# A change to a kernel

A Trainium2 kernel in Tile for eight cores. Each change is traced through the code before it is run; then its result is given, and at the end why.

## The inputs

From the reference program:

~~~python
D_MODEL = 1024
BATCH = 1
SEQ = 512
DEPTH = 1
CHUNK = 64
N_META = 16
D_CONV = D_MODEL // 4
CONV_WIDTH = 31
N_Q_HEADS = 8
N_KV_HEADS = 2
HEAD_DIM = 64
D_ATTN = N_Q_HEADS * HEAD_DIM
D_KV = N_KV_HEADS * HEAD_DIM
WINDOW = 128
N_PREV_CHUNKS = WINDOW // CHUNK - 1
N_HGRN_HEADS = 4
HGRN_DIM = 64
D_HGRN = N_HGRN_HEADS * HGRN_DIM
D_MIX = D_CONV + D_ATTN + D_HGRN
IN_SPLITS = (2 * D_CONV, D_ATTN, D_KV, D_KV, D_HGRN, D_HGRN, D_HGRN, D_HGRN)
D_IN_PROJ = 2 * D_CONV + D_ATTN + 2 * D_KV + 4 * D_HGRN
N_GROUPS = 4
EXPERTS_PER_GROUP = 8
N_EXPERTS = N_GROUPS * EXPERTS_PER_GROUP
TOP_K = 2
D_EXPERT = D_MODEL // 4
EPS = 1e-6
kernel_name = "hymba_chunked_conv_swa_hgrn2_hmoe"
_drawn_inputs = setup_float32
def setup_float32(seed: int = 0) -> dict:
    key = jax.random.key(0)
    ks = jax.random.split(key, 24)
    def n(k, shape, scale):
        return scale * jax.random.normal(k, shape, jnp.float32)
    return {
        "x": n(ks[0], (BATCH, SEQ, D_MODEL), 1.0),
        "meta_tokens": n(ks[1], (N_META, D_MODEL), 1.0),
        "mix_norm": 1.0 + n(ks[2], (DEPTH, D_MODEL), 0.02),
        "w_in": n(ks[3], (DEPTH, D_MODEL, D_IN_PROJ), D_MODEL ** -0.5),
        "conv_dw_w": n(ks[4], (DEPTH, CONV_WIDTH, D_CONV), CONV_WIDTH ** -0.5),
        "conv_dw_b": n(ks[5], (DEPTH, D_CONV), 0.02),
        "conv_ln_g": 1.0 + n(ks[6], (DEPTH, D_CONV), 0.02),
        "conv_ln_b": n(ks[7], (DEPTH, D_CONV), 0.02),
        "attn_sinks": n(ks[8], (DEPTH, N_Q_HEADS), 0.5),
        "hgrn_lb_logits": n(ks[9], (DEPTH, D_HGRN), 0.5),
        "hgrn_norm_g": 1.0 + n(ks[10], (DEPTH, D_HGRN), 0.02),
        "w_out": n(ks[11], (DEPTH, D_MIX, D_MODEL), D_MIX ** -0.5),
        "ffn_norm": 1.0 + n(ks[12], (DEPTH, D_MODEL), 0.02),
        "w_router_group": n(ks[13], (DEPTH, D_MODEL, N_GROUPS), D_MODEL ** -0.5),
        "b_router_group": n(ks[14], (DEPTH, N_GROUPS), 0.01),
        "w_router_expert": n(ks[15], (DEPTH, D_MODEL, N_EXPERTS), D_MODEL ** -0.5),
        "b_router_expert": n(ks[16], (DEPTH, N_EXPERTS), 0.01),
        "w_exp_gate": n(ks[17], (DEPTH, N_EXPERTS, D_MODEL, D_EXPERT), D_MODEL ** -0.5),
        "w_exp_up": n(ks[18], (DEPTH, N_EXPERTS, D_MODEL, D_EXPERT), D_MODEL ** -0.5),
        "w_exp_down": n(ks[19], (DEPTH, N_EXPERTS, D_EXPERT, D_MODEL), D_EXPERT ** -0.5),
        "final_norm": 1.0 + n(ks[20], (D_MODEL,), 0.02),
    }
def setup_float32(seed=0):
    import zlib
    import numpy as np
    out = dict(_drawn_inputs(seed))
    spreads = {}
    factors = {'conv_ln_g': 9.369,
     'conv_ln_b': 3.949,
     'attn_sinks': 15.319,
     'hgrn_norm_g': 11.845,
     'b_router_group': 11.442,
     'b_router_expert': 12.745,
     'final_norm': 8.67,
     'ffn_norm': 2.673}
    for name, (base, spread) in spreads.items():
        noise = np.random.default_rng([zlib.crc32(name.encode()), seed]).standard_normal(out[name].shape)
        drawn = base * np.exp(spread * noise) if base else spread * noise
        out[name] = __import__('jax').numpy.asarray(drawn.astype(out[name].dtype))
    for name, factor in factors.items():
        out[name] = (out[name] * factor).astype(out[name].dtype)
    return out
def setup_inputs():
    return {k: jnp.asarray(v).astype(jnp.bfloat16) for k, v in setup_float32(0).items()}
~~~

## The kernel

This version passes the check below. Parts that the changes do not touch are left out, as marked.

~~~python
import numpy as np
import ml_dtypes
import concourse.tile as tile
import concourse.bass as bass
from concourse import mybir
BF = mybir.dt.bfloat16
F32 = mybir.dt.float32
F16 = mybir.dt.float16
I32 = mybir.dt.int32
U8 = mybir.dt.uint8
ALU = mybir.AluOpType
AF = mybir.ActivationFunctionType
AX = mybir.AxisListType
ET = mybir.EngineType
COMPUTE = {ET.PE, ET.DVE, ET.Activation, ET.Pool}
G8 = [list(range(8))]
EPS = 1e-6
C = 96
DBG = None
def input_shard_spec():
    return {}
def _consts():
    bf = ml_dtypes.bfloat16
    r = np.arange(128)
    ident = np.eye(128)
    iota1 = np.tile(np.arange(1, C + 1)[None], (128, 1))
    lt = (r[:, None] < r[None, :])
    i4 = np.tile(np.eye(32), (4, 1))
# ... lines 29 to 56 left out
def kernel(tc, ins, outs):
# ... lines 58 to 63 left out
    V, S, P, T = nc.vector, nc.scalar, nc.gpsimd, nc.tensor
    def dbg(name, ap):
        if DBG is not None:
            DBG(nc, name, ap)
    with tc.sbuf_pool(name="sb", bufs=1) as sb, tc.psum_pool(name="ps", bufs=1) as pp:
        shared = {"X": "s1", "fin0": "s1", "fin1": "s3", "xTb": "s1", "part": "s2", "whi": "s2", "XgT": "s3", "xt": "s3", "Yg": "s4", "wt": "s4", "Z0": "s5", "wlo": "s5",
                  "tg": "s6", "dist": "s6", "sgl": "s7", "sm": "s7", "jk": "s9", "sqj": "s9", "ovf": "wo", "wo": "wo"}
        def st(shape, dt, name):
            return sb.tile(shape, dt, name=name, tag=shared.get(name, name))
        def pb(name, n=512, dt=F32):
            return pp.tile([128, n], dt, name=name, tag="b", bufs=4)
        def ph(name):
            return pp.tile([128, 2, 512], F32, name=name, tag="h", bufs=2)
# ... lines 77 to 81 left out
        D_ = nc.sync.dma_start
# ... lines 83 to 86 left out
        S.dma_start(out=xt[0:16, 4, :], in_=ins["meta_tokens"][:, :])
        NCB = 128 * 3 + 32 + C + 64
        cb = st([128, NCB], BF, "cb")
        D_(out=cb[:], in_=cb_d[:, :])
        ident, lt, pqb, i4 = cb[:, 0:128], cb[:, 128:256], cb[:, 256:384], cb[:, 384:416]
        iota1 = cb[:, 416:416 + C]
# ... lines 93 to 99 left out
        def ldw(col0, n, start):
            D_(out=wt[:, :, col0:col0 + n], in_=w_in[0, :, bass.ds(start, n)].rearrange("(k p) c -> p k c", p=128))
# ... lines 102 to 126 left out
        cvb = st([64, 3, 256], BF, "cvb")
# ... lines 128 to 137 left out
        wgu = st([128, 4, 8, 512], BF, "wgu")
        wdn = st([128, 4, 2, 1024], BF, "wdn")
        def load_expert(g, after=None):
            if after is not None:
                P.tensor_copy(wgu[0:1, g, 0, 0:1], after)
                P.tensor_copy(wgu[0:1, g, 0, 256:257], after)
                P.tensor_copy(wdn[0:1, g, 0, 0:1], after)
            D_(out=wgu[:, g, :, 0:256], in_=ins["w_exp_gate"][0, bass.ds(pid + 8 * g, 1), :, :].rearrange("e (k p) f -> p (e k) f", p=128))
            D_(out=wgu[:, g, :, 256:512], in_=ins["w_exp_up"][0, bass.ds(pid + 8 * g, 1), :, :].rearrange("e (k p) f -> p (e k) f", p=128))
            D_(out=wdn[:, g], in_=ins["w_exp_down"][0, bass.ds(pid + 8 * g, 1), :, :].rearrange("e (k p) f -> p (e k) f", p=128))
# ... lines 148 to 166 left out
        negh = st([128, 5], F32, "negh")
# ... lines 168 to 179 left out
        D = st([128, 4, 32], F32, "D")
# ... lines 181 to 209 left out
        for a in (0, 1, 2, 3, 4):
            M = 128 if a < 4 else 16
# ... lines 212 to 219 left out
        def scale_w(c0, c1, l1, eng):
            for k in range(8):
                if eng is V:
                    V.tensor_scalar(whi[:, k, c0:c1], wt[:, k, c0:c1], gmix[:, k:k + 1], None, ALU.mult)
                else:
                    S.activation(whi[:, k, c0:c1], wt[:, k, c0:c1], AF.Copy, scale=gmix[:, k:k + 1])
            for k in range(8):
                V.scalar_tensor_tensor(wlo[:, k, c0:l1], wt[:, k, c0:l1], gmix[:, k:k + 1], whi[:, k, c0:l1], ALU.mult, ALU.subtract)
# ... lines 228 to 296 left out
        def small_level(li, kt, qt):
            pl = ph("pl")
            for H in range(2):
                hs = slice(64 * H, 64 * H + 64)
                for b2 in range(2):
                    for i in range(4):
                        c = b2 * 128 + i * 32
                        T.matmul(pl[32 * i:32 * i + 32, H, b2 * 32:b2 * 32 + 32], kt[hs, c:c + 32], qt[hs, c:c + 32], start=True, stop=True, tile_position=(64 * H, 32 * i))
            return lambda: V.copy_predicated(D[:].rearrange("p (h b) t -> p h (b t)", h=2), masks[:, li, :].rearrange("p (h t) -> p h t", h=2), pl[:, :, 0:64])
        def split(hi_, lo_, src):
            S.copy(hi_, src)
            V.tensor_sub(lo_, src, hi_)
# ... lines 309 to 315 left out
        Q, K = Qs[0][:], kk[:, 16:272]
        m, li = 1, 0
        while m <= 128:
# ... lines 319 to 322 left out
                    def diag():
                        for i in range(4):
                            bl = slice(32 * i, 32 * i + 32)
                            S.copy(ATh[bl, :, bl], D[bl, :, :])
                            P.tensor_sub(ATl[bl, :, bl], D[bl, :, :], ATh[bl, :, bl])
# ... lines 328 to 342 left out
                def store(m=m, pl=pl):
                    if m == 32:
                        for i in (0, 2):
                            r_, c_ = slice(32 * i, 32 * i + 32), slice(32 * i + 32, 32 * i + 64)
                            split(ATh[r_, :, c_].rearrange("p (h b) t -> p h b t", h=2), ATl[r_, :, c_].rearrange("p (h b) t -> p h b t", h=2),
                                  pl[r_, :, 0:64].rearrange("p h (b t) -> p h b t", b=2))
                    elif m == 64:
                        split(ATh[0:64, :, 64:128].rearrange("p (h b) t -> p h b t", h=2), ATl[0:64, :, 64:128].rearrange("p (h b) t -> p h b t", h=2),
                              pl[0:64, :, 0:128].rearrange("p h (b t) -> p h b t", b=2))
                    else:
                        split(E128[0][:], E128[1][:], pl[:, :, 0:128])
# ... lines 354 to 356 left out
            def vw(ap):
                return ap.rearrange("p (n h m) -> p n h m", h=2, m=m)
# ... lines 359 to 363 left out
            Q, K = Qn, Kn
# ... lines 365 to 405 left out
        V.tensor_sub(wrl[:], wrf[:], wrh[:])
        crecv = st([64, 8, 32], F32, "crecv")
        Ya = st([128, 4, 64], F16, "Ya")
        Yh = st([128, 4, 64], BF, "Yh")
        mixers = tc.collective(replica_groups=G8, shared_outs=[crecv[:], Ya[:], Yh[:]], sems=3)
        cc = mixers.__enter__()
        hC = st([128, 272], F32, "hC")
        chl = st([128, 2, 272], BF, "chl")
        for H in range(2):
            c0 = 0 if H == 0 else 16
            rows = slice(64 * H + 32, 64 * H + 64)
            S.activation(tC[rows, c0:], uC[64 * H:64 * H + 32, c0:], AF.Tanh)
            V.scalar_tensor_tensor(hC[rows, c0:], tC[rows, c0:], 1.0, uC[rows, c0:], ALU.add, ALU.mult)
            S.copy(chl[rows, 0, c0:], hC[rows, c0:])
            V.tensor_sub(chl[rows, 1, c0:], hC[rows, c0:], chl[rows, 0, c0:])
            for j in range(4):
                cp = (V.tensor_copy, V.tensor_copy, P.tensor_copy, S.copy)[j]
                d0 = (14 if H == 0 else 286) - j
                cp(Hs[32 * j:32 * j + 32, :, d0:d0 + 272 - c0], chl[rows, :, c0:])
        sk = st([128, 1], F32, "sk")
        V.tensor_copy(sk[:], sink_b[:])
        sink8 = st([128, 1], F32, "sink8")
        V.tensor_scalar(sink8[:], sk[:], 8.0, None, ALU.mult)
        S.activation(dist[:], dist[:], AF.Copy, scale=slope[:])
        pA = pb("pA")
        pAm = pb("pAm", 64)
        for k in range(8):
            T.matmul(pA[:], whi[:, k, 352:480], xTb[:, k, 16:528], start=(k == 0), stop=(k == 7))
        for k in range(8):
            T.matmul(pAm[:, 0:16], whi[:, k, 352:480], xTb[:, k, 0:16], start=(k == 0), stop=(k == 7))
        qa = st([64, 512], F16, "qa")
        ka = st([64, 528], F16, "ka")
        S.copy(qa[:], pA[0:64, :])
        V.tensor_mul(ka[:, 0:512], pA[64:128, :], rsF[64:128, 16:528])
        V.tensor_mul(ka[:, 512:528], pAm[64:128, 0:16], rsF[64:128, 0:16])
        cvf = st([64, 3, 256], F32, "cvf")
        P.tensor_copy(cvf[:, 0, :], cvb[:, 0, :])
        P.tensor_scalar(cvf[:, 1:3, :], cvb[:, 1:3, :], 0.5, None, ALU.mult)
        gg = st([128, 4, 32], F32, "gg")
        ug = st([128, 4, 32], F32, "ug")
        for a in (4, 0, 1, 2, 3):
            pv = pb("pv")
            M = 128 if a < 4 else 16
            c0 = 16 + a * 128 if a < 4 else 0
            for k in range(8):
                lv = xTb[:, k, c0:c0 + M]
                T.matmul(pv[0:M, 0:160], lv, whi[:, k, 192:352], start=(k == 0), stop=(k == 7), skip_group_check=True)
                if k < 7:
                    T.matmul(pv[0:M, 0:96], lv, wlo[:, k, 192:288], start=False, stop=False, skip_group_check=True)
                if k == 6:
                    T.matmul(pv[0:M, 0:96], xTb[:, 7, c0:c0 + M], wlo[:, 7, 192:288], start=False, stop=False, skip_group_check=True)
            S.activation(ivh[0:M, a, :], pv[0:M, 0:64], AF.Copy, scale=rst[0:M, a:a + 1])
            V.scalar_tensor_tensor(ivl[0:M, a, :], pv[0:M, 0:64], rst[0:M, a:a + 1], ivh[0:M, a, :], ALU.mult, ALU.subtract)
            S.activation(vb[0:M, a, :], pv[0:M, 96:160], AF.Copy, scale=rst[0:M, a:a + 1])
            if a < 4:
                S.activation(ug[:, a, :], pv[:, 64:96], AF.Copy, scale=rsth[:, a:a + 1])
        S.activation(gg[:], ug[:], AF.Tanh)
        V.scalar_tensor_tensor(gg[:], gg[:], 1.0, ug[:], ALU.add, ALU.mult)
        V.tensor_tensor(gg[:], gg[:], ngb[:].unsqueeze(1).to_broadcast([128, 4, 32]), ALU.mult)
        mx = st([128, 4], F32, "mx")
        sm = st([128, 4, 208], F32, "sm")
        for j in range(4):
            sp = pb("sp", 208)
# ... lines 469 to 472 left out
            T.matmul(sp[:, c0:192], qa[:, j * 128:(j + 1) * 128], ka[:, lo_k:128 * j + 128], start=True, stop=True)
            T.matmul(sp[:, 192:208], qa[:, j * 128:(j + 1) * 128], ka[:, 512:528], start=True, stop=True)
            V.scalar_tensor_tensor(sm[:, j, :], sp[:, 0:208], rst[:, j:j + 1], dist[:, j, :], ALU.mult, ALU.add)
            V.tensor_reduce(mx[:, j:j + 1], sm[:, j, :], AX.X, ALU.max)
            V.tensor_scalar(mx[:, j:j + 1], mx[:, j:j + 1], sink8[:], -0.125, ALU.max, ALU.mult)
        pr = st([128, 4, 208], F16, "pr")
        den = st([128, 4], F32, "den")
        esk = st([128, 4], F32, "esk")
        rden = st([128, 4], F32, "rden")
        pcv = pb("pcv")
        csend = st([128, 4, 32], F32, "csend")
        z = st([64, 256], F32, "z")
        bst = st([64, 6], F32, "bst")
        mv = st([64, 2], F32, "mv")
        rv = st([64, 1], F32, "rv")
        ez = st([64, 256], F32, "ez")
        zb = st([64, 2, 256], BF, "zb")
        Yc = st([128, 4, 64], BF, "Yc")
        osq = st([128, 256], F32, "osq")
# ... lines 492 to 496 left out
        asend = st([64, 512], F16, "asend")
        with tc.manual_schedule(engines=COMPUTE):
            for b in range(4):
                i = 0
                for h in range(2):
                    for m in range(8):
                        lv = Hs[:, h, 4 * m + 128 * b:4 * m + 128 * b + 128]
                        T.matmul(pcv[:, b * 32:b * 32 + 32], lv, cwd[:, m, :], start=(i == 0), stop=(i == 15))
                        i += 1
            for j in range(4):
                S.activation(pr[:, j, :], sm[:, j, :], AF.Exp, bias=mx[:, j:j + 1], scale=0.125, accum_out=den[:, j:j + 1])
            S.copy(csend[:].rearrange("p b c -> p (b c)"), pcv[:, 0:128])
            inc_c = cc.remote_dma_broadcast_einops(crecv[:], csend[:], remote_sem=cc.sems[0], rearrange="R (S p) b c -> S (b p) R c", sizes=dict(b=4))
            oh = pb("oh")
            for tb in range(4):
                sl = slice(tb * 64, tb * 64 + 64)
                ops = []
                def three(h_, l_, c_):
                    ops.extend([(h_, ivh[:, c_, :]), (h_, ivl[:, c_, :]), (l_, ivh[:, c_, :])])
                three(ATh[:, tb, :], ATl[:, tb, :], tb)
                three(EMh[:, tb * 128:(tb + 1) * 128], EMl[:, tb * 128:(tb + 1) * 128], 4)
                if tb % 2 == 1:
                    three(E128[0][:, tb // 2, :], E128[1][:, tb // 2, :], tb - 1)
                if tb >= 2:
                    for s in range(2):
                        three(E256[0][:, s, (tb - 2) * 128:(tb - 1) * 128], E256[1][:, s, (tb - 2) * 128:(tb - 1) * 128], s)
                for i, (l_, r_) in enumerate(ops):
                    T.matmul(oh[:, sl], l_, r_, start=(i == 0), stop=(i == len(ops) - 1))
            S.activation(osq[:], oh[:, 0:256], AF.Square)
            S.activation(esk[:], mx[:], AF.Exp, bias=sk[:])
            cc.wait_inc(cc.sems[0], inc_c, acquire=[crecv[:]])
            V.tensor_add(z[:], crecv[:].rearrange("p r c -> p (r c)"), cvf[:, 0, :])
            V.bn_stats(bst[:], z[:])
            V.bn_aggr(mv[:], bst[:])
            V.tensor_scalar(rv[:], mv[:, 1:2], EPS, None, ALU.add)
            P.tensor_tensor(rv[:], rv[:], negh[0:64, 0:1], ALU.pow)
            V.tensor_add(den[:], den[:], esk[:])
            V.reciprocal(rden[:], den[:])
            for j in range(4):
                if j < 2:
                    V.tensor_scalar(pr[:, j, :], pr[:, j, :], rden[:, j:j + 1], None, ALU.mult)
                else:
                    S.activation(pr[:, j, :], pr[:, j, :], AF.Copy, scale=rden[:, j:j + 1])
            V.tensor_reduce(hr[:], osq[:].rearrange("p (b e) -> p b e", b=4), AX.X, ALU.add)
            V.tensor_scalar(hr[:], hr[:], 1.0 / 64, EPS, ALU.mult, ALU.add)
            P.tensor_tensor(hr[:], hr[:], negh[:, 0:4], ALU.pow)
            pT = pb("pT", 512, F16)
            pT2 = pb("pT2", 512, F16)
            for j in range(4):
                T.transpose(pT[:, j * 128:(j + 1) * 128], pr[:, j, 64:192], identh)
            for j in range(1, 4):
                T.transpose(pT2[64:128, j * 128:(j + 1) * 128], pr[:, j, 0:64], identh, tile_position=(0, 64))
            for j in range(4):
                T.transpose(pT2[0:16, j * 128:(j + 1) * 128], pr[:, j, 192:208], identh, tile_position=(0, 0))
            S.copy(pTs[:], pT[:])
            V.tensor_scalar(z[:], z[:], mv[:, 0:1], rv[:], ALU.subtract, ALU.mult)
            V.tensor_mul(z[:], z[:], cvf[:, 1, :])
            V.tensor_add(z[:], z[:], cvf[:, 2, :])
            S.activation(ez[:], z[:], AF.Tanh)
            V.tensor_copy(pTp[64:128, 128:512], pT2[64:128, 128:512])
            V.tensor_copy(pTm[0:16, :], pT2[0:16, :])
# ... lines 558 to 565 left out
            V.tensor_tensor(yh[:], gg[:], oh[:, 0:256].rearrange("p (b e) -> p b e", b=4)[:, :, 0:32], ALU.mult)
            S.copy(yb[:, :, 0, :], yh[:])
            V.tensor_sub(yb[:, :, 1, :], yh[:], yb[:, :, 0, :])
            pyt = pb("pyt", 512, BF)
            for tb in range(4):
                T.transpose(pyt[0:64, tb * 128:(tb + 1) * 128], yb[:, tb].rearrange("p h e -> p (h e)"), ident)
            S.copy(asend[:].rearrange("c (s b p) -> c b s p", s=8, b=4), po[0:64, :].rearrange("c (b s p) -> c b s p", b=4, s=8))
            inc_a = cc.remote_dma_broadcast_einops(Ya[:], asend[:], remote_sem=cc.sems[1], rearrange="R (c p) (S t) -> S (R p) c t", sizes=dict(c=4, t=64))
            V.scalar_tensor_tensor(z[:], ez[:], 1.0, z[:], ALU.add, ALU.mult)
            V.tensor_copy(hsend[:].rearrange("c (s b p) -> c b s p", s=8, b=4), pyt[0:64, :].rearrange("c (b s p) -> c b s p", b=4, s=8))
            inc_h = cc.remote_dma_broadcast_einops(Yh[:], hsend[:], remote_sem=cc.sems[2], rearrange="R (c p) (S t) -> S (R p) c t", sizes=dict(c=4, t=64))
            S.copy(zb[:, 0, :], z[:])
            V.tensor_sub(zb[:, 1, :], z[:], zb[:, 0, :])
            pct = pb("pct", 256, BF)
            for h_ in range(2):
                for k in range(2):
                    T.transpose(pct[:, (h_ * 2 + k) * 64:(h_ * 2 + k + 1) * 64], zb[:, h_, k * 128:(k + 1) * 128], ident[0:64, 0:64])
            V.tensor_copy(Yc[:].rearrange("p c t -> p (c t)"), pct[:])
        dbg("asend", asend[:])
        dbg("yh", yh[:].rearrange("p b e -> p (b e)"))
        dbg("Yc", Yc[:].rearrange("p c t -> p (c t)"))
        cc.wait_inc(cc.sems[1], inc_a, acquire=[Ya[:]])
        cc.wait_inc(cc.sems[2], inc_h, acquire=[Yh[:]])
        mixers.__exit__(None, None, None)
        dbg("Yh", Yh[:].rearrange("p c t -> p (c t)"))
        dbg("Ya", Ya[:].rearrange("p c t -> p (c t)"))
        part = st([128, 4, 1024], BF, "part")
        P.memset(part[:], 0.0)
        thr = st([1, 5], F32, "thr")
        for i in range(5):
            P.memset(thr[:, i:i + 1], float(C * (i + 1)))
        load_expert(2, Yh[0:1, 0, 0:1])
        pw = pb("pw")
        kts = [(Yc[:, 0], 0), (Yc[:, 1], 1), (Yc[:, 2], 0), (Yc[:, 3], 1)] + [(Ya[:, c], 2 + c) for c in range(4)] + \
              [(Yh[:, 0], 6), (Yh[:, 1], 7), (Yh[:, 2], 6), (Yh[:, 3], 7)]
        for i, (yt, kr) in enumerate(kts):
            for j in range(2):
                for q_ in range(4):
                    T.matmul(pw[32 * q_:32 * q_ + 32, j * 256:(j + 1) * 256], yt[:, 32 * j:32 * j + 32], wo[:, kr, q_ * 256:(q_ + 1) * 256],
                             start=(i == 0 and j == 0), stop=(i == 11), tile_position=(0, 32 * q_), skip_group_check=True)
        h = st([128, 2, 256], F32, "h")
        jk = st([128, 256], F32, "jk")
        hh = st([128, 2, 256], BF, "hh")
        hl_ = st([128, 2, 256], BF, "hl_")
        sqs = st([128, 2], F32, "sqs")
        r2 = st([128, 3], F32, "r2")
        V.memset(r2[:], 1.0)
        hg = st([128, 2, 256], F32, "hg")
        xs = st([128, 2, 256], BF, "xs")
        X = st([128, 8, 512], BF, "X")
# ... lines 616 to 618 left out
        def rowscale(hp, name):
            s_ = st([128, 1], F32, "s_" + name)
            S.activation(jk[:], hp, AF.Square, accum_out=s_[:])
            pS = pb("ps_" + name, 64)
            T.matmul(pS[:, 0:1], pqf[:], s_[:], start=True, stop=True)
            r_ = st([128, 1], F32, "r_" + name)
            V.tensor_scalar(r_[:], pS[:, 0:1], 1.0 / 1024, EPS, ALU.mult, ALU.add)
            P.tensor_tensor(r_[:], r_[:], negh[:, 0:1], ALU.pow)
            return r_
        dispatch = tc.collective(replica_groups=G8, shared_outs=[X[:], cw8[:]], sems=2)
        cc = dispatch.__enter__()
        with tc.manual_schedule(engines=COMPUTE):
            for j in range(2):
                V.tensor_add(h[:, j, :], pw[:, j * 256:(j + 1) * 256], x_own[:, j, :])
                S.activation(jk[:], h[:, j, :], AF.Square, accum_out=sqs[:, j:j + 1])
            V.tensor_copy(hh[:], h[:])
            P.tensor_sub(hl_[:], h[:], hh[:])
            xtp = pb("xtp", 512, BF)
            for fb in range(2):
                for j in range(2):
                    T.transpose(xtp[:, (fb * 2 + j) * 128:(fb * 2 + j + 1) * 128], hh[:, j, fb * 128:(fb + 1) * 128], ident)
            pS = pb("pS", 64)
            T.matmul(pS[:, 0:2], pqf[:], sqs[:], start=True, stop=True)
            for j in range(2):
                T.matmul(pS[32 * j:32 * j + 32, 2:3], pqf[:, 0:32], sqs[:, j:j + 1], start=True, stop=True, tile_position=(0, 32 * j), skip_group_check=True)
            V.tensor_scalar(r2[:, 0:2], pS[:, 0:2], 1.0 / 1024, EPS, ALU.mult, ALU.add)
            V.tensor_scalar(r2[0:64, 2:3], pS[0:64, 2:3], 1.0 / 1024, EPS, ALU.mult, ALU.add)
            P.tensor_tensor(r2[:], r2[:], negh[:, 0:3], ALU.pow)
            for j in range(2):
                V.tensor_tensor(hg[:, j, :], h[:, j, :], gffn[:], ALU.mult)
            for fb in range(2):
                S.copy(xT[:, fb].rearrange("p q j t -> p j q t"), xtp[:, fb * 256:(fb + 1) * 256].rearrange("p (j q t) -> p j q t", j=2, q=4))
            xtl = pb("xtl", 512, BF)
            for fb in range(2):
                for j in range(2):
                    T.transpose(xtl[:, (fb * 2 + j) * 128:(fb * 2 + j + 1) * 128], hl_[:, j, fb * 128:(fb + 1) * 128], ident)
            for fb in range(2):
                S.copy(xT[:, 2 + fb].rearrange("p q j t -> p j q t"), xtl[:, fb * 256:(fb + 1) * 256].rearrange("p (j q t) -> p j q t", j=2, q=4))
            V.tensor_scalar(xs[:, 0, :], hg[:, 0, :], r2[:, 0:1], None, ALU.mult)
            S.activation(xs[:, 1, :], hg[:, 1, :], AF.Copy, scale=r2[:, 1:2])
            inc_x = cc.remote_dma_broadcast_einops(X[:], xs[:].rearrange("p j f -> p (j f)"), remote_sem=cc.sems[0], repeat="R (x p) f -> S (R p) x f", sizes=dict(x=8))
            prt = pb("prt", 64)
            i = 0
            for hl, wr_ in ((0, wrh), (0, wrl), (1, wrh)):
                for fb in range(2):
                    for q_ in range(4):
                        T.matmul(prt[0:64, 0:36], xT[:, 2 * hl + fb, q_].rearrange("p j t -> p (j t)"), wr_[:, q_ * 2 + fb, :], start=(i == 0), stop=(i == 23))
                        i += 1
            V.scalar_tensor_tensor(lg[:], prt[0:64, 0:36], r2[0:64, 2:3], rb_b[:], ALU.mult, ALU.add)
            wps2 = ph("wps2")
            for i in range(12):
                T.matmul(wps2[:, 0, :], ones_b[:], xs[:].rearrange("p j f -> p (j f)"), start=True, stop=True)
        dbg("h", h[:].rearrange("p j f -> p (j f)"))
        dbg("lg", lg[:])
        gmx = st([64, 1], F32, "gmx")
        V.tensor_reduce(gmx[:], lg[:, 0:4], AX.X, ALU.max)
        pen = st([64, 4], F32, "pen")
        V.tensor_scalar(pen[:], lg[:, 0:4], gmx[:], -1.0e30, ALU.is_lt, ALU.mult)
        ngm = st([64, 1], F32, "ngm")
        V.tensor_scalar(ngm[:], gmx[:], -1.0, None, ALU.mult)
        eg = st([64, 4], F32, "eg")
        gs = st([64, 1], F32, "gs")
        S.activation(eg[:], lg[:, 0:4], AF.Exp, bias=ngm[:], accum_out=gs[:])
        le = st([64, 32], F32, "le")
        V.tensor_tensor(le[:].rearrange("p (g e) -> p g e", g=4), lg[:, 4:36].rearrange("p (g e) -> p g e", g=4),
                        pen[:].unsqueeze(2).to_broadcast([64, 4, 8]), ALU.add)
        top = st([64, 8], F32, "top")
        V.max(top[:], le[:])
        nm1 = st([64, 1], F32, "nm1")
        V.tensor_scalar(nm1[:], top[:, 0:1], -1.0, None, ALU.mult)
        ee = st([64, 32], F32, "ee")
        S.activation(ee[:], le[:], AF.Exp, bias=nm1[:])
        e2 = st([64, 1], F32, "e2")
        S.activation(e2[:], top[:, 1:2], AF.Exp, bias=nm1[:])
        dn = st([64, 1], F32, "dn")
        V.scalar_tensor_tensor(dn[:], e2[:], 1.0, gs[:], ALU.add, ALU.mult)
        V.reciprocal(dn[:], dn[:])
        ms2 = st([64, 32], F32, "ms2")
# ... lines 697 to 702 left out
        cc.wait_inc(cc.sems[1], inc_w, acquire=[cw8[:]])
        dispatch.__exit__(None, None, None)
        load_expert(3, cw8[0:1, 0, 0:1])
        w = cw8[:].rearrange("p a (g c) -> p (a g) c", g=4)[:, :, bass.ds(vid, 1)].rearrange("p s o -> p (s o)")
        mk = st([128, 16], BF, "mk")
        V.tensor_scalar(mk[:], w, 0.0, None, ALU.is_gt)
        pc = pb("pc", 64)
        T.matmul(pc[:, 0:16], lt, mk[:], start=True, stop=False, skip_group_check=True)
# ... lines 711 to 716 left out
        pos = st([128, 16], F32, "pos")
        V.scalar_tensor_tensor(pos[:], pc[:, 0:16], 1.0, mk[:], ALU.add, ALU.mult)
        wtb = st([128, 4], BF, "wtb")
        with nc.allow_low_precision("one nonzero bf16 term"):
            V.tensor_reduce(wtb[:], w.rearrange("p (a g) -> p a g", g=4), AX.X, ALU.add)
        NS = 4 * C
# ... lines 723 to 728 left out
        tg = st([128, 4, 2 * C], F32, "tg")
        sgl = st([128, 4, 2 * C], F32, "sgl")
        flip = [0]
        pys = {}
        def evac(out, in_):
            flip[0] ^= 1
            (V.tensor_copy if flip[0] else S.copy)(out, in_)
        def gather(gp):
            for k in range(8):
                pg = pb("pg")
                for a in range(4):
                    lv = X[:, (k // 2) * 2 + a % 2, (a // 2) * 256 + (k % 2) * 128:(a // 2) * 256 + (k % 2) * 128 + 128]
                    T.matmul(pg[:, 0:2 * C], lv, sel[:, a, gp * 2 * C:(gp + 1) * 2 * C], start=(a == 0), stop=(a == 3))
                (S.copy if gp == 0 else evac)(XgT[:, k, gp * 2 * C:(gp + 1) * 2 * C], pg[:, 0:2 * C])
        def gate_up(g):
            pgu = pb("pgu")
            for ft in range(4):
                for k in range(8):
                    T.matmul(pgu[:, ft * C:(ft + 1) * C], wgu[:, g, k, ft * 128:(ft + 1) * 128], XgT[:, k, g * C:(g + 1) * C], start=(k == 0), stop=(k == 7))
            S.activation(tg[:, g], pgu[:, 0:2 * C], AF.Tanh, scale=0.5)
            V.scalar_tensor_tensor(sgl[:, g], tg[:, g], 1.0, pgu[:, 0:2 * C], ALU.add, ALU.mult)
            V.scalar_tensor_tensor(act[:, g].rearrange("p h s -> p (h s)"), sgl[:, g], 0.5, pgu[:, 2 * C:4 * C], ALU.mult, ALU.mult)
        def down(g):
            for n in range(2):
                for h2 in range(2):
                    for i in range(3):
                        u = 3 * g + i
                        if u % 4 == 0 and n == 0 and h2 == 0:
                            pys[u // 4] = ph("py")
                        c_ = 32 * (u % 4)
                        T.matmul(pys[u // 4][c_:c_ + 32, n, :], act[:, g, h2, 32 * i:32 * i + 32], wdn[:, g, h2, n * 512:(n + 1) * 512],
                                 start=(h2 == 0), stop=(h2 == 1), tile_position=(0, c_), skip_group_check=True)
        def down_out(g):
            (V.tensor_copy if g == 3 else S.copy)(Yg[:, g - 1, :].rearrange("p (n f) -> p n f", n=2), pys[g - 1][:])
        def combine():
            pws = pb("pws", 64)
            for i in range(3):
                for a in range(4):
                    T.matmul(pws[:, i:i + 1], sel[:, a, i * 128:(i + 1) * 128], wtb[:, a:a + 1], start=(a == 0), stop=(a == 3))
            V.tensor_copy(wsl[:], pws[:, 0:3])
            for i in range(3):
                pt = pb("pct2", 512, BF)
                for a in range(4):
                    T.transpose(pt[:, a * 128:(a + 1) * 128], sel[:, a, i * 128:(i + 1) * 128], ident)
                S.activation(cT[:, i].rearrange("p a t -> p (a t)"), pt[:], AF.Copy, scale=wsl[:, i:i + 1])
        for gp in range(2):
            for a in range(4):
                for g in (2 * gp, 2 * gp + 1):
                    V.tensor_scalar(sel[:, a, g * C:(g + 1) * C], iota1, pos[:, a * 4 + g:a * 4 + g + 1], None, ALU.is_equal)
        nx = st([1, 5], F32, "nx")
        nxc = st([1, 4, 5], F32, "nxc")
        V.tensor_tensor(nxc[:], pc[0:1, 16:20].unsqueeze(2).to_broadcast([1, 4, 5]), thr[:].unsqueeze(1).to_broadcast([1, 4, 5]), ALU.is_gt)
        V.tensor_reduce(nx[:, 0:4], nxc[:], AX.X, ALU.add)
        V.tensor_reduce(nx[:, 4:5], nx[:, 0:4], AX.X, ALU.add)
        nxi = st([1, 5], I32, "nxi")
        V.tensor_copy(nxi[:], nx[:])
        with tc.manual_schedule(engines={ET.PE}):
            gather(0)
            gate_up(0)
            gate_up(1)
            down(0)
            gather(1)
            n_all = nc.values_load(nxi[0:1, 4:5], min_val=0, max_val=5)
            down(1)
            down_out(1)
            combine()
            gate_up(2)
            gate_up(3)
            down(2)
        Z = [st([128, 2, 1024], BF, "Z%d" % j) for j in range(2)]
        with tc.If(n_all > 0):
            ovf = st([128, 8192], BF, "ovf")
            XgX = ovf[:, 0:8 * C].rearrange("p (k s) -> p k s", k=8)
            selX = ovf[:, 1024:1024 + 4 * C].rearrange("p (a s) -> p a s", a=4)
            YgX = ovf[0:C, 2048:3072]
            cTX = ovf[0:C, 3072:3584]
            actX = ovf[:, 4096:4096 + 2 * C]
            posx = st([128, 4, 1], F32, "posx")
            with tc.For_i(0, 4, 1) as g:
                n_g = nc.values_load(nxi[0:1, bass.ds(g, 1)], min_val=0, max_val=5)
                V.tensor_copy(posx[:], pos[:].rearrange("p (a g) -> p a g", g=4)[:, :, bass.ds(g, 1)])
                with tc.For_i(0, n_g, 1):
                    V.tensor_scalar(posx[:], posx[:], -float(C), None, ALU.add)
                    for a in range(4):
                        V.tensor_scalar(selX[:, a, :], iota1, posx[:, a, :], None, ALU.is_equal)
                    for k in range(8):
                        pg = pb("pgx")
                        for a in range(4):
                            lv = X[:, (k // 2) * 2 + a % 2, (a // 2) * 256 + (k % 2) * 128:(a // 2) * 256 + (k % 2) * 128 + 128]
                            T.matmul(pg[:, 0:C], lv, selX[:, a, :], start=(a == 0), stop=(a == 3))
                        evac(XgX[:, k, :], pg[:, 0:C])
                    pgu = pb("pgux")
                    for ft in range(4):
                        for k in range(8):
                            T.matmul(pgu[:, ft * C:(ft + 1) * C], wgu[:, bass.ds(g, 1), k, ft * 128:(ft + 1) * 128], XgX[:, k, :], start=(k == 0), stop=(k == 7))
                    S.activation(tg[:, 0], pgu[:, 0:2 * C], AF.Tanh, scale=0.5)
                    V.scalar_tensor_tensor(sgl[:, 0], tg[:, 0], 1.0, pgu[:, 0:2 * C], ALU.add, ALU.mult)
                    V.scalar_tensor_tensor(actX, sgl[:, 0], 0.5, pgu[:, 2 * C:4 * C], ALU.mult, ALU.mult)
                    pyx = ph("pyx")
                    for n in range(2):
                        for h2 in range(2):
                            T.matmul(pyx[0:C, n, :], actX[:, h2 * C:(h2 + 1) * C], wdn[:, bass.ds(g, 1), h2, n * 512:(n + 1) * 512], start=(h2 == 0), stop=(h2 == 1))
                    V.tensor_copy(YgX[:, 0:512], pyx[0:C, 0, :])
                    S.copy(YgX[:, 512:1024], pyx[0:C, 1, :])
                    pwx = pb("pwx", 64)
                    for a in range(4):
                        T.matmul(pwx[0:C, 0:1], selX[:, a, :], wtb[:, a:a + 1], start=(a == 0), stop=(a == 3))
                    wsx = st([128, 1], F32, "wsx")
                    V.tensor_copy(wsx[0:C], pwx[0:C, 0:1])
                    pt = pb("pctx", 512, BF)
                    for a in range(4):
                        T.transpose(pt[0:C, a * 128:(a + 1) * 128], selX[:, a, :], ident)
                    S.activation(cTX, pt[0:C, :], AF.Copy, scale=wsx[0:C])
                    for a in range(4):
                        for n in range(2):
                            px = pb("px")
                            T.matmul(px[:], cTX[:, a * 128:(a + 1) * 128], YgX[:, n * 512:(n + 1) * 512], start=True, stop=True)
                            pv_ = part[:, a, n * 512:(n + 1) * 512]
                            V.tensor_add(pv_, px[:], pv_)
        down_out(2)
        down(3)
        down_out(3)
        fin_ = [st([128, 8, 256], BF, "fin%d" % j) for j in range(2)]
        fin = [t_[:] for t_ in fin_]
        fo = [st([128, 256], BF, "fo%d" % j) for j in range(2)]
        h2_ = [st([128, 256], F32, "h2_%d" % j) for j in range(2)]
        def store(j):
            for a2 in range(2):
                (nc.sync if a2 == 0 else nc.scalar).dma_start(
                    out=outs[0][0].rearrange("(j a r) (q f) -> j a r q f", j=2, a=2, q=4)[j, a2],
                    in_=fin[j].rearrange("r (q a) f -> a r q f", a=2)[a2])
        with tc.collective(replica_groups=G8, shared_outs=[Z[0][:], Z[1][:], fin[0], fin[1]], sems=4) as cc:
            incs = []
            for j in range(2):
                quads = [(a, n, pb("pq2")) for a in (2 * j, 2 * j + 1) for n in range(2)]
                for a, n, pq2 in quads:
                    for i in range(3 if j else 2):
                        T.matmul(pq2[:], cT[:, i, a, :], Yg[:, i, n * 512:(n + 1) * 512], start=(i == 0), stop=(i == 2 and n == 0))
                    if n == 1:
                        T.matmul(pq2[:], ident, part[:, a, 512:1024], start=False, stop=(j == 1))
                for a, n, pq2 in quads:
                    if j == 0:
                        T.matmul(pq2[:], cT[:, 2, a, :], Yg[:, 2, n * 512:(n + 1) * 512], start=False, stop=True)
                    if n == 0:
                        V.tensor_add(part[:, a, 0:512], pq2[:], part[:, a, 0:512])
                    else:
                        S.copy(part[:, a, 512:1024], pq2[:])
                incs.append(cc.remote_dma_broadcast_einops(Z[j][:].rearrange("p a f -> p (a f)"), part[:, 2 * j:2 * j + 2, :].rearrange("p a f -> p (a f)"),
                                                           remote_sem=cc.sems[j], rearrange="R (S p) f -> S (R p) f"))
            incs2 = []
# ... lines 879 to 894 left out
~~~

## The check

Each version is built for the chip and then run in the instruction-level simulator with its race detector on. The run must end, and the outputs must be finite and agree with the reference within bounds. A version can fail by a data race, a semaphore race, a deadlock, NaN or inf, wrong values, a read of memory that it has not written, or a refusal by the build. The simulator fills memory that was never written with NaN and refuses most reads of bytes that still belong to an earlier tile. Tile gives a tile its slot at its first write; tiles of one tag take their slots in the order in which the code first writes them, while other ready work may be reordered; a deadlock over slots is found when the kernel is built. The race detector takes semaphore waits and drains, with what follows from them, as order. Queue order serves between TensorE's matmuls and transposes, except in the row-tile case below; on another engine it does not order a compute instruction's write after an earlier compute instruction's read, whatever the distance. It also counts as data races, when nothing orders them, two engines on one PSUM bank and 32-partition quadrant, reads included; two matmuls from different row tiles of one tiling mode into one bank and quadrant; and two Pool instructions in which different Q7 cores both read or both write the same 16 partitions, the cores being counted from each operand's start partition. A wait on an engine's compute instruction covers its earlier compute instructions. Most reads of SBUF or PSUM bytes last written under another tensor's name are refused, padding included.

## Change 1, to the kernel above

~~~diff
--- before.py
+++ after.py
@@ -439,8 +439,6 @@
         V.tensor_mul(ka[:, 0:512], pA[64:128, :], rsF[64:128, 16:528])
         V.tensor_mul(ka[:, 512:528], pAm[64:128, 0:16], rsF[64:128, 0:16])
         cvf = st([64, 3, 256], F32, "cvf")
-        P.tensor_copy(cvf[:, 0, :], cvb[:, 0, :])
-        P.tensor_scalar(cvf[:, 1:3, :], cvb[:, 1:3, :], 0.5, None, ALU.mult)
         gg = st([128, 4, 32], F32, "gg")
         ug = st([128, 4, 32], F32, "ug")
         for a in (4, 0, 1, 2, 3):
@@ -479,6 +477,8 @@
         den = st([128, 4], F32, "den")
         esk = st([128, 4], F32, "esk")
         rden = st([128, 4], F32, "rden")
+        P.tensor_copy(cvf[:, 0, :], cvb[:, 0, :])
+        P.tensor_scalar(cvf[:, 1:3, :], cvb[:, 1:3, :], 0.5, None, ALU.mult)
         pcv = pb("pcv")
         csend = st([128, 4, 32], F32, "csend")
         z = st([64, 256], F32, "z")
@@ -503,10 +503,12 @@
                         lv = Hs[:, h, 4 * m + 128 * b:4 * m + 128 * b + 128]
                         T.matmul(pcv[:, b * 32:b * 32 + 32], lv, cwd[:, m, :], start=(i == 0), stop=(i == 15))
                         i += 1
-            for j in range(4):
+            for j in range(2):
                 S.activation(pr[:, j, :], sm[:, j, :], AF.Exp, bias=mx[:, j:j + 1], scale=0.125, accum_out=den[:, j:j + 1])
             S.copy(csend[:].rearrange("p b c -> p (b c)"), pcv[:, 0:128])
             inc_c = cc.remote_dma_broadcast_einops(crecv[:], csend[:], remote_sem=cc.sems[0], rearrange="R (S p) b c -> S (b p) R c", sizes=dict(b=4))
+            for j in range(2, 4):
+                S.activation(pr[:, j, :], sm[:, j, :], AF.Exp, bias=mx[:, j:j + 1], scale=0.125, accum_out=den[:, j:j + 1])
             oh = pb("oh")
             for tb in range(4):
                 sl = slice(tb * 64, tb * 64 + 64)
@@ -525,11 +527,6 @@
             S.activation(osq[:], oh[:, 0:256], AF.Square)
             S.activation(esk[:], mx[:], AF.Exp, bias=sk[:])
             cc.wait_inc(cc.sems[0], inc_c, acquire=[crecv[:]])
-            V.tensor_add(z[:], crecv[:].rearrange("p r c -> p (r c)"), cvf[:, 0, :])
-            V.bn_stats(bst[:], z[:])
-            V.bn_aggr(mv[:], bst[:])
-            V.tensor_scalar(rv[:], mv[:, 1:2], EPS, None, ALU.add)
-            P.tensor_tensor(rv[:], rv[:], negh[0:64, 0:1], ALU.pow)
             V.tensor_add(den[:], den[:], esk[:])
             V.reciprocal(rden[:], den[:])
             for j in range(4):
@@ -537,6 +534,11 @@
                     V.tensor_scalar(pr[:, j, :], pr[:, j, :], rden[:, j:j + 1], None, ALU.mult)
                 else:
                     S.activation(pr[:, j, :], pr[:, j, :], AF.Copy, scale=rden[:, j:j + 1])
+            V.tensor_add(z[:], crecv[:].rearrange("p r c -> p (r c)"), cvf[:, 0, :])
+            V.bn_stats(bst[:], z[:])
+            V.bn_aggr(mv[:], bst[:])
+            V.tensor_scalar(rv[:], mv[:, 1:2], EPS, None, ALU.add)
+            P.tensor_tensor(rv[:], rv[:], negh[0:64, 0:1], ALU.pow)
             V.tensor_reduce(hr[:], osq[:].rearrange("p (b e) -> p b e", b=4), AX.X, ALU.add)
             V.tensor_scalar(hr[:], hr[:], 1.0 / 64, EPS, ALU.mult, ALU.add)
             P.tensor_tensor(hr[:], hr[:], negh[:, 0:4], ALU.pow)
@@ -589,8 +591,6 @@
         mixers.__exit__(None, None, None)
         dbg("Yh", Yh[:].rearrange("p c t -> p (c t)"))
         dbg("Ya", Ya[:].rearrange("p c t -> p (c t)"))
-        part = st([128, 4, 1024], BF, "part")
-        P.memset(part[:], 0.0)
         thr = st([1, 5], F32, "thr")
         for i in range(5):
             P.memset(thr[:, i:i + 1], float(C * (i + 1)))
@@ -603,6 +603,8 @@
                 for q_ in range(4):
                     T.matmul(pw[32 * q_:32 * q_ + 32, j * 256:(j + 1) * 256], yt[:, 32 * j:32 * j + 32], wo[:, kr, q_ * 256:(q_ + 1) * 256],
                              start=(i == 0 and j == 0), stop=(i == 11), tile_position=(0, 32 * q_), skip_group_check=True)
+        part = st([128, 4, 1024], BF, "part")
+        P.memset(part[:], 0.0)
         h = st([128, 2, 256], F32, "h")
         jk = st([128, 256], F32, "jk")
         hh = st([128, 2, 256], BF, "hh")
@@ -632,7 +634,7 @@
                 V.tensor_add(h[:, j, :], pw[:, j * 256:(j + 1) * 256], x_own[:, j, :])
                 S.activation(jk[:], h[:, j, :], AF.Square, accum_out=sqs[:, j:j + 1])
             V.tensor_copy(hh[:], h[:])
-            P.tensor_sub(hl_[:], h[:], hh[:])
+            V.tensor_sub(hl_[:], h[:], hh[:])
             xtp = pb("xtp", 512, BF)
             for fb in range(2):
                 for j in range(2):
@@ -666,7 +668,7 @@
                         i += 1
             V.scalar_tensor_tensor(lg[:], prt[0:64, 0:36], r2[0:64, 2:3], rb_b[:], ALU.mult, ALU.add)
             wps2 = ph("wps2")
-            for i in range(12):
+            for i in range(9):
                 T.matmul(wps2[:, 0, :], ones_b[:], xs[:].rearrange("p j f -> p (j f)"), start=True, stop=True)
         dbg("h", h[:].rearrange("p j f -> p (j f)"))
         dbg("lg", lg[:])
@@ -782,7 +784,8 @@
         V.tensor_reduce(nx[:, 4:5], nx[:, 0:4], AX.X, ALU.add)
         nxi = st([1, 5], I32, "nxi")
         V.tensor_copy(nxi[:], nx[:])
-        with tc.manual_schedule(engines={ET.PE}):
+        Z = [st([128, 2, 1024], BF, "Z%d" % j) for j in range(2)]
+        with tc.manual_schedule(engines={ET.PE, ET.DVE, ET.Activation}):
             gather(0)
             gate_up(0)
             gate_up(1)
@@ -795,59 +798,58 @@
             gate_up(2)
             gate_up(3)
             down(2)
-        Z = [st([128, 2, 1024], BF, "Z%d" % j) for j in range(2)]
-        with tc.If(n_all > 0):
-            ovf = st([128, 8192], BF, "ovf")
-            XgX = ovf[:, 0:8 * C].rearrange("p (k s) -> p k s", k=8)
-            selX = ovf[:, 1024:1024 + 4 * C].rearrange("p (a s) -> p a s", a=4)
-            YgX = ovf[0:C, 2048:3072]
-            cTX = ovf[0:C, 3072:3584]
-            actX = ovf[:, 4096:4096 + 2 * C]
-            posx = st([128, 4, 1], F32, "posx")
-            with tc.For_i(0, 4, 1) as g:
-                n_g = nc.values_load(nxi[0:1, bass.ds(g, 1)], min_val=0, max_val=5)
-                V.tensor_copy(posx[:], pos[:].rearrange("p (a g) -> p a g", g=4)[:, :, bass.ds(g, 1)])
-                with tc.For_i(0, n_g, 1):
-                    V.tensor_scalar(posx[:], posx[:], -float(C), None, ALU.add)
-                    for a in range(4):
-                        V.tensor_scalar(selX[:, a, :], iota1, posx[:, a, :], None, ALU.is_equal)
-                    for k in range(8):
-                        pg = pb("pgx")
+            with tc.If(n_all > 0):
+                ovf = st([128, 8192], BF, "ovf")
+                XgX = ovf[:, 0:8 * C].rearrange("p (k s) -> p k s", k=8)
+                selX = ovf[:, 1024:1024 + 4 * C].rearrange("p (a s) -> p a s", a=4)
+                YgX = ovf[0:C, 2048:3072]
+                cTX = ovf[0:C, 3072:3584]
+                actX = ovf[:, 4096:4096 + 2 * C]
+                posx = st([128, 4, 1], F32, "posx")
+                with tc.For_i(0, 4, 1) as g:
+                    n_g = nc.values_load(nxi[0:1, bass.ds(g, 1)], min_val=0, max_val=5)
+                    V.tensor_copy(posx[:], pos[:].rearrange("p (a g) -> p a g", g=4)[:, :, bass.ds(g, 1)])
+                    with tc.For_i(0, n_g, 1):
+                        V.tensor_scalar(posx[:], posx[:], -float(C), None, ALU.add)
                         for a in range(4):
-                            lv = X[:, (k // 2) * 2 + a % 2, (a // 2) * 256 + (k % 2) * 128:(a // 2) * 256 + (k % 2) * 128 + 128]
-                            T.matmul(pg[:, 0:C], lv, selX[:, a, :], start=(a == 0), stop=(a == 3))
-                        evac(XgX[:, k, :], pg[:, 0:C])
-                    pgu = pb("pgux")
-                    for ft in range(4):
+                            V.tensor_scalar(selX[:, a, :], iota1, posx[:, a, :], None, ALU.is_equal)
                         for k in range(8):
-                            T.matmul(pgu[:, ft * C:(ft + 1) * C], wgu[:, bass.ds(g, 1), k, ft * 128:(ft + 1) * 128], XgX[:, k, :], start=(k == 0), stop=(k == 7))
-                    S.activation(tg[:, 0], pgu[:, 0:2 * C], AF.Tanh, scale=0.5)
-                    V.scalar_tensor_tensor(sgl[:, 0], tg[:, 0], 1.0, pgu[:, 0:2 * C], ALU.add, ALU.mult)
-                    V.scalar_tensor_tensor(actX, sgl[:, 0], 0.5, pgu[:, 2 * C:4 * C], ALU.mult, ALU.mult)
-                    pyx = ph("pyx")
-                    for n in range(2):
-                        for h2 in range(2):
-                            T.matmul(pyx[0:C, n, :], actX[:, h2 * C:(h2 + 1) * C], wdn[:, bass.ds(g, 1), h2, n * 512:(n + 1) * 512], start=(h2 == 0), stop=(h2 == 1))
-                    V.tensor_copy(YgX[:, 0:512], pyx[0:C, 0, :])
-                    S.copy(YgX[:, 512:1024], pyx[0:C, 1, :])
-                    pwx = pb("pwx", 64)
-                    for a in range(4):
-                        T.matmul(pwx[0:C, 0:1], selX[:, a, :], wtb[:, a:a + 1], start=(a == 0), stop=(a == 3))
-                    wsx = st([128, 1], F32, "wsx")
-                    V.tensor_copy(wsx[0:C], pwx[0:C, 0:1])
-                    pt = pb("pctx", 512, BF)
-                    for a in range(4):
-                        T.transpose(pt[0:C, a * 128:(a + 1) * 128], selX[:, a, :], ident)
-                    S.activation(cTX, pt[0:C, :], AF.Copy, scale=wsx[0:C])
-                    for a in range(4):
+                            pg = pb("pgx")
+                            for a in range(4):
+                                lv = X[:, (k // 2) * 2 + a % 2, (a // 2) * 256 + (k % 2) * 128:(a // 2) * 256 + (k % 2) * 128 + 128]
+                                T.matmul(pg[:, 0:C], lv, selX[:, a, :], start=(a == 0), stop=(a == 3))
+                            evac(XgX[:, k, :], pg[:, 0:C])
+                        pgu = pb("pgux")
+                        for ft in range(4):
+                            for k in range(8):
+                                T.matmul(pgu[:, ft * C:(ft + 1) * C], wgu[:, bass.ds(g, 1), k, ft * 128:(ft + 1) * 128], XgX[:, k, :], start=(k == 0), stop=(k == 7))
+                        S.activation(tg[:, 0], pgu[:, 0:2 * C], AF.Tanh, scale=0.5)
+                        V.scalar_tensor_tensor(sgl[:, 0], tg[:, 0], 1.0, pgu[:, 0:2 * C], ALU.add, ALU.mult)
+                        V.scalar_tensor_tensor(actX, sgl[:, 0], 0.5, pgu[:, 2 * C:4 * C], ALU.mult, ALU.mult)
+                        pyx = [pb("pyx") for n in range(2)]
                         for n in range(2):
-                            px = pb("px")
-                            T.matmul(px[:], cTX[:, a * 128:(a + 1) * 128], YgX[:, n * 512:(n + 1) * 512], start=True, stop=True)
-                            pv_ = part[:, a, n * 512:(n + 1) * 512]
-                            V.tensor_add(pv_, px[:], pv_)
-        down_out(2)
-        down(3)
-        down_out(3)
+                            for h2 in range(2):
+                                T.matmul(pyx[n][0:C, :], actX[:, h2 * C:(h2 + 1) * C], wdn[:, bass.ds(g, 1), h2, n * 512:(n + 1) * 512], start=(h2 == 0), stop=(h2 == 1))
+                        V.tensor_copy(YgX[:, 0:512], pyx[0][0:C, :])
+                        S.copy(YgX[:, 512:1024], pyx[1][0:C, :])
+                        pwx = pb("pwx", 64)
+                        for a in range(4):
+                            T.matmul(pwx[0:C, 0:1], selX[:, a, :], wtb[:, a:a + 1], start=(a == 0), stop=(a == 3))
+                        wsx = st([128, 1], F32, "wsx")
+                        V.tensor_copy(wsx[0:C], pwx[0:C, 0:1])
+                        pt = pb("pctx", 512, BF)
+                        for a in range(4):
+                            T.transpose(pt[0:C, a * 128:(a + 1) * 128], selX[:, a, :], ident)
+                        S.activation(cTX, pt[0:C, :], AF.Copy, scale=wsx[0:C])
+                        for a in range(4):
+                            for n in range(2):
+                                px = pb("px")
+                                T.matmul(px[:], cTX[:, a * 128:(a + 1) * 128], YgX[:, n * 512:(n + 1) * 512], start=True, stop=True)
+                                pv_ = part[:, a, n * 512:(n + 1) * 512]
+                                V.tensor_add(pv_, px[:], pv_)
+            down_out(2)
+            down(3)
+            down_out(3)
         fin_ = [st([128, 8, 256], BF, "fin%d" % j) for j in range(2)]
         fin = [t_[:] for t_ in fin_]
         fo = [st([128, 256], BF, "fo%d" % j) for j in range(2)]
~~~

### Trace

1. The diff, hunk by hunk.
 - Hunks 1 and 2: the two Pool writes of `cvf` ([64,3,256] F32, from `cvb`) move from before the `pv` loop to after the `sp` loop, still before `manual_schedule`.
 - Hunk 3: the four Exp activations into `pr` and `den` split, with j=0,1 before the `csend` copy and j=2,3 after the `crecv` broadcast on `cc.sems[0]`.
 - Hunks 4 and 5: the convolution statistics (`z`, `bst`, `mv`, `rv`) move behind the `den`, `rden` and `pr` scaling.
 - Hunks 6 and 7: `part` (tag s2, shared with `whi`) and its memset move behind the `pw` matmuls.
 - Hunk 8: `hl_` is computed by VectorE in place of Pool.
 - Hunk 9: the `wps2` loop runs 9 times, not 12.
 - Hunks 10 and 11: the `Z` tile() calls move up; the manual schedule takes PE, DVE and Activation; the `If`, `down_out(2)`, `down(3)` and `down_out(3)` come inside it; `pyx` becomes two tiles of tag b in place of one of tag h.

2. `cvf`. Its readers are `V.tensor_add(z[:], crecv..., cvf[:, 0, :])` and the two later lines with `cvf[:, 1, :]` and `cvf[:, 2, :]`. All stand after the moved writers. Planes 0 and 1:3 together cover all three. Both instructions start at partition 0, so core k serves partitions 16k to 16k+15 in each, and they write disjoint columns. The source `cvb` is a tile of its own tag, with no printed rewrite. The access is ordered by Tile's tracking.

3. The Exp split. Per engine, ScalarE now issues exp 0, exp 1, the copy of `pcv` to `csend`, exp 2, exp 3, Square of `oh`, then `esk`. Can ScalarE wait on something behind itself? The copy needs the 64 `pcv` matmuls (4 b × 16), which need only `Hs` and `cwd`. Square needs the `oh` matmuls, which follow `pcv` on PE and read no `pr`. Tag b is first written in the same order as before, `pcv` then `oh`. `den` columns 0 to 3 are all written before `V.tensor_add(den[:], den[:], esk[:])`. No cycle appears.

4. The semaphore of that exchange. `inc_c = cc.remote_dma_broadcast_einops(crecv..., remote_sem=cc.sems[0]...)` still precedes `cc.wait_inc(cc.sems[0], inc_c, acquire=[crecv[:]])`, once each. No core sends only after waiting, so eight cores cannot wait in a ring on it. The first read of `crecv` is still after the acquire. Increments on sems 1 and 2 are untouched.

5. The moved statistics. VectorE order is now: `den` add, reciprocal, scaling of `pr` j=0 and 1, then `z`, `bst`, `mv`, `rv`, then `hr`. The consumer of `mv` and `rv` is `V.tensor_scalar(z[:], z[:], mv[:, 0:1], rv[:], ALU.subtract, ALU.mult)`, after the transposes and still behind all writers. Pool keeps its order, `rv` pow and then `hr` pow. The `pr` transposes need all four scalings: j=0,1 on VectorE, now earlier, and j=2,3 on ScalarE after `rden`. `rden` needs only `esk` and `den`. The Trainium skill's VectorE page warns that DRAIN does not make a same-engine read after write safe; Tile places the semaphores, and `manual_schedule` fixes order without removing dependencies (the passing block already chains such VectorE pairs). Closed by the writer order above.

6. `part`. Question: can its memset land on `whi` while it is read? The `whi` reads printed are the `pA`, `pAm` and `pv` matmuls, all traced earlier. Tag s2 is first written by `whi`, then `part`; the slot comes with the memset, behind `whi`'s release. Do the lines jumped over need `part`? `thr`, `load_expert(2, ...)` and the `pw` matmuls do not name it. Its first other accesses are in the `If` and the final `quads`. On Pool, `memset(part)` starts at partition 0, as do the `thr` memsets, so the cores match. It is clear.

7. `V.tensor_sub(hl_[:], h[:], hh[:])`. F32 minus BF16 into BF16, all in SBUF, all from partition 0, and the same form as `V.tensor_sub(yb[:, :, 1, :], ...)`. `hh` is written by the line before, also VectorE; Tile orders it. The reader is the `xtl` transposes, later. Both inputs are in one quadrant, so this instruction cannot be the first of a pair that hangs by the Trainium skill's VectorE page. `hg` only reads `h`.

8. `wps2`. Each matmul is `start=True, stop=True` over the same 512 columns of one bank; no printed reader exists. Nine trips differ from twelve only in time.

9. Tag h in the last block. With u = 3g+i: g=0 writes `pys[0]` rows 0 to 95. g=1 writes `pys[0]` rows 96 to 127 (u=3) and `pys[1]` rows 0 to 63 (u=4,5). g=2 writes `pys[1]` rows 64 to 127 (u=6,7) and `pys[2]` rows 0 to 31 (u=8). g=3 writes `pys[2]` rows 32 to 127. There are two slots. `pys[2]` is first written in `down(2)` and needs the slot of `pys[0]`, freed by `down_out(1)`, which stands on ScalarE before `combine`. ScalarE reaches it: ahead stand the evacuations and tanh of groups 0 and 1, each fed by PE work issued before `down(2)`. That holds.

10. Now the `If`. At its entry `pys[1]` and `pys[2]` hold both h slots, and `down_out(2)` is fixed on ScalarE after the `If`. Would a tile inside the `If` need tag h? The old `pyx = ph("pyx")` would, and in fixed order would wait for `down_out(2)` behind it. The new line is `pyx = [pb("pyx") for n in range(2)]`, so no h request remains inside. The cycle is closed by that line.

11. Tag b inside the `If`, four slots. At entry `pgu` of groups 2 and 3, `pws` and `pct2` all have their last readers before it. Per inner trip: eight `pg`, each evacuated in order; `pgux`, read by tanh and two VectorE operations; `pyx[0]`, `pyx[1]`; `pwx`; `pctx`; eight `px`. At the first `pyx` write `pgux` is already finished, since `actX` is its last reader and the matmul reads `actX`. `pyx[0]`, `pyx[1]`, `pwx` and `pctx` make four at most, all evacuated before `YgX` and `cTX` feed `px`. Each `px` frees by its `tensor_add`. No cycle appears.

12. Shape of the new operands. `pyx[n][0:C, :]` is 96 partitions × 512 F32, 2 KiB, one bank; h2=0 starts and h2=1 adds. Reads `pyx[0][0:C, :]` into `YgX[:, 0:512]` and `pyx[1][0:C, :]` into `YgX[:, 512:1024]` match. VectorE and ScalarE read different tiles, hence different banks.

13. Fixed DVE and ACT order elsewhere. `nxi` is written by VectorE before the block, so the `n_all` load on any engine waits only on `pc` and `thr`. `gather(1)` alternates `evac`, and PE's next `pg` waits at most for an earlier evacuation. Before gate_up(2), VectorE does `wsl`, fed by `pws`; ScalarE then scales `cT`. PE, DVE and ACT all follow one program order, so each data wait points backward. `down(3)` needs `act[:, 3]`, made before the `If`. `down_out(3)` is VectorE after all of `pys[2]`.

14. Moving `Z` only moves the tile() calls; the slot for tag s5 is taken at first write, in the collective, so `wlo` is untouched. `ovf` still follows `wo`, whose printed matmul readers are done. Whether an `If` may stand inside `manual_schedule` on three engines is builder behaviour that no printed line decides; a values load there already passed.

15. Weighing. No fault was found. The riskiest new access is `pyx` inside the `If` with both h slots held, closed by its move to `pb`. What remains uncertain is the nesting of control flow in a manual block. The forecast is a pass.

Verdict before the run: it passes the check (chance of passing: 83 in 100).

### Result

The version passed the check.

## Why change 1 passed

A near version deadlocked:

~~~text
concourse.bass_interp.DeadlockException: Deadlock detected!
Tile fin0_1934 (needed by I-1940, InstRemoteDMABroadcastHostgenTriggerAnt from kernel.py::862) is waiting for a slot of tag 's1' of pool 'sb' (bufs=1); all of that tag's slots are held by X_1251.
Tile pyx_1875 (needed by I-1744, BassTileConditionalBlock from kernel.py::801) is waiting for a slot of tag 'h' of pool 'ps' (bufs=2); all of that tag's slots are held by py_1614, py_1733.
If the tiles on a line above must be live at the same time, raise bufs= for their tag or give some of them another tag.
[cut]
~~~

From that version to this one:

~~~diff
--- before.py
+++ after.py
@@ -827,10 +827,10 @@
                         V.scalar_tensor_tensor(sgl[:, 0], tg[:, 0], 1.0, pgu[:, 0:2 * C], ALU.add, ALU.mult)
                         V.scalar_tensor_tensor(actX, sgl[:, 0], 0.5, pgu[:, 2 * C:4 * C], ALU.mult, ALU.mult)
-                        pyx = ph("pyx")
+                        pyx = [pb("pyx") for n in range(2)]
                         for n in range(2):
                             for h2 in range(2):
-                                T.matmul(pyx[0:C, n, :], actX[:, h2 * C:(h2 + 1) * C], wdn[:, bass.ds(g, 1), h2, n * 512:(n + 1) * 512], start=(h2 == 0), stop=(h2 == 1))
-                        V.tensor_copy(YgX[:, 0:512], pyx[0:C, 0, :])
-                        S.copy(YgX[:, 512:1024], pyx[0:C, 1, :])
+                                T.matmul(pyx[n][0:C, :], actX[:, h2 * C:(h2 + 1) * C], wdn[:, bass.ds(g, 1), h2, n * 512:(n + 1) * 512], start=(h2 == 0), stop=(h2 == 1))
+                        V.tensor_copy(YgX[:, 0:512], pyx[0][0:C, :])
+                        S.copy(YgX[:, 512:1024], pyx[1][0:C, :])
                         pwx = pb("pwx", 64)
                         for a in range(4):
~~~

The place most likely to break is tag `h` (`bufs=2`) at the `If`. By recount, `down(2)` covers u=6, 7, 8: it fills the end of `pys[1]` and opens `pys[2]`. Both slots are therefore held on entering `with tc.If(n_all > 0):`, and `pys[1]` is released only by `down_out(2)`, an `S.copy`, which the new manual block over PE, DVE and Activation fixes behind the `If`.

`pyx = [pb("pyx") for n in range(2)]` keeps it right: nothing inside the `If` asks for tag `h`.

The near version kept `pyx = ph("pyx")`. Its message says `pyx_1875`, needed by the `BassTileConditionalBlock` I-1744, waits for tag `h`, held by `py_1614` and `py_1733` (likely `pys[1]` and `pys[2]`). The `If` is scheduled as one unit, so it cannot start without that slot, and the slot's release stands behind it. The `fin0_1934` line, waiting on `X_1251`, is likely a consequence, since `X` is read inside the `If`.

In the kernel before the change, `ph("pyx")` stood in the same place, but the manual block took only PE and ended before the `If`: the release copy was not pinned behind the `If`. The deciding rule, that a tile takes its slot at its first write and waits while earlier tiles hold every slot of its tag, comes from the check's text and the message.

The trace in hindsight. The forecast was right, and step 10 decided it: both `h` slots held, `down_out(2)` behind the `If`, `pyx` moved to `pb`. Step 9's unit counts and step 11's four `b` tiles recount correctly.

Step 6 is false where it lists the printed `whi` reads as the `pA`, `pAm` and `pv` matmuls: `scale_w` also reads `whi[:, k, c0:l1]` on VectorE. Its conclusion stands, because Tile gives `part` the slot only behind the release of `whi`, which depends on all of its accessors.

Step 14 rested on a guess, whether the builder accepts an `If` inside the three-engine block; the pass settles that for the build and simulator. Behaviour on a chip is not run.

To carry over. When a manual schedule is widened to the engines that evacuate PSUM and takes in an `If`, list the slots held on entry and check that no tile inside the `If` needs a slot whose release is now fixed behind it.
